# A change to a kernel

A Trainium2 kernel in raw Bass. Each change is traced through the code before it is run; then its result is given, and at the end why.

## The inputs

From the reference program:

~~~python
D_MODEL = 1024
BATCH = 1
SEQ = 256
DEPTH = 2
N_HEADS = 8
HEAD_DIM = 64
QK_WIDTH = 2 * N_HEADS * HEAD_DIM
V_WIDTH = N_HEADS * 2 * HEAD_DIM
Q_BLOCK = 128
ATTN_SCALE = HEAD_DIM ** -0.5
CONV_WIDTH = 31
D_FF = 3584
N_EXPERTS = 8
TOP_K = 2
PLE_DIM = 256
N_EVEN = (DEPTH + 1) // 2
N_ODD = DEPTH // 2
NORM_EPS = 1e-6
LN_EPS = 1e-5
kernel_name = 'hybrid_diffattn_conformer_moe_ple'
~~~

The reference program's inputs, by name, type and shape:

~~~text
x: float32 [1, 256, 1024]
p: float32 [2, 1, 256, 256]
mix_norm_g: float32 [2, 1024]
ffn_norm_g: float32 [2, 1024]
attn_w_qkv: float32 [1, 1024, 3072]
attn_w_o: float32 [1, 1024, 1024]
attn_g_q: float32 [1, 2, 64]
attn_g_k: float32 [1, 2, 64]
attn_lam_q1: float32 [1, 64]
attn_lam_k1: float32 [1, 64]
attn_lam_q2: float32 [1, 64]
attn_lam_k2: float32 [1, 64]
attn_g_sub: float32 [1, 128]
conv_w_pw1: float32 [1, 1024, 2048]
conv_b_pw1: float32 [1, 2048]
conv_w_dw: float32 [1, 31, 1024]
conv_b_dw: float32 [1, 1024]
conv_ln_g: float32 [1, 1024]
conv_ln_b: float32 [1, 1024]
conv_w_pw2: float32 [1, 1024, 1024]
conv_b_pw2: float32 [1, 1024]
ffn_w_gate: float32 [1, 1024, 3584]
ffn_w_up: float32 [1, 1024, 3584]
ffn_w_down: float32 [1, 3584, 1024]
moe_w_router: float32 [1, 1024, 8]
moe_b_router: float32 [1, 8]
moe_w_gate: float32 [1, 8, 1024, 3584]
moe_w_up: float32 [1, 8, 1024, 3584]
moe_w_down: float32 [1, 8, 3584, 1024]
ple_w_proj: float32 [2, 256, 1024]
ple_norm_g: float32 [2, 1024]
ple_gate_norm_g: float32 [2, 1024]
ple_w_gate: float32 [2, 1024, 1024]
~~~

## The kernel

This version passes the check below. Parts that the changes do not touch are left out, as marked.

~~~python
from contextlib import ExitStack
import concourse.bass as bass
from concourse import mybir
F32 = mybir.dt.float32
F32R = mybir.dt.float32r
I32 = mybir.dt.int32
ACT = mybir.ActivationFunctionType
ALU = mybir.AluOpType
AX = mybir.AxisListType.X
P = 128
CW = 512
UNIT = 2 * CW
# ... lines 13 to 15 left out
CG = 32
RING = 14
SPLIT = 4
def program(nc, x, p, mix_norm_g, ffn_norm_g, attn_w_qkv, attn_w_o, attn_g_q, attn_g_k,
# ... lines 20 to 24 left out
    _, S, D = x.shape
    T = S // P
    KT = D // P
    FF = ffn_w_gate.shape[2]
    STEPS = FF // CW
# ... lines 30 to 32 left out
    TAPS = conv_w_dw.shape[1]
    NQKV = attn_w_qkv.shape[2] // CW
    NO = D // CW
    LIGHT = P // 2
# ... lines 37 to 39 left out
    EXTRA = P // 4
# ... lines 41 to 52 left out
    U_FFN = U_WO + 4 * NO
    JOB = 3 * STEPS * 4
    U_PROJ0 = U_FFN + JOB - 4
# ... lines 56 to 64 stand in the diff
    wpw1, wpw2 = conv_w_pw1[0], conv_w_pw2[0]
    with ExitStack() as ctx:
        def sb(name, shape, dt=F32, to=ctx):
# ... lines 68 to 74 stand in the diff
        ident = sb("identity", [P, P])
        iota = sb("iota", [P, P])
        ones = sb("ones", [P, P])
        vecs = sb("column_vectors", [P, 96])
        small = sb("small", [P, 160])
        rbias = sb("router_bias", [P, NE])
# ... lines 81 to 89 stand in the diff
            ("lambda_vectors", [P, 4, HD], F32), ("stacked_identity", [P, CG], F32))
# ... lines 91 to 97 stand in the diff
        ahi, alo = overlay(("act_hi", [P, KT, S], F32R), ("act_lo", [P, KT, S], F32R))
        prob, amix, amixT, ident_r, mask_r = overlay(("prob", [P, 3, 2, 3 * P], F32), ("mixed_prob", [P, 2, 3 * P], F32),
# ... lines 100 to 106 left out
        sg, hid, hThi, hTlo, ysb, sel, selg, selT = overlay(
            ("silu_gate", [P, T, CW], F32), ("hidden", [P, T, CW], F32),
            ("hidden_T_hi", [P, T, CW], F32R), ("hidden_T_lo", [P, T, CW], F32R),
            ("expert_out", [P, D], F32), ("one_hot", [P, T, P], F32),
            ("one_hot_gated", [P, T, P], F32), ("one_hot_gated_T", [P, S], F32))
        _, hTf, _, selgl, _, hidl, sell = overlay(
            ("before_hidden_T", [P, 2 * T * CW], F32), ("hidden_T", [P, 4, P], F32),
# ... lines 114 to 120 stand in the diff
        sg_row, hid_row, hThi_row, hTlo_row = row_of(sg), row_of(hid), row_of(hThi), row_of(hTlo)
        cT, cy, csq = overlay(("conv_in_T", [P, KT, TAPS + S], F32), ("conv_out_T", [P, KT, S], F32),
                              ("conv_square", [P, KT, S], F32))
        emb, _, sgm, gbc, pThi, pTlo = overlay(
            ("embedding", [P, T, D], F32), ("beside_hidden_T", [P, D], F32), ("gate_sigmoid", [P, T, CW], F32),
# ... lines 126 to 135 stand in the diff
        def w4(b):
            at = W4_AT + b % 4 * TAPG * P
            return shared[:, at:at + TAPG * P].rearrange("p (k n) -> p k n", k=TAPG)
        ps = ctx.enter_context(nc.psum_tensor("psum", [P, 8, CW], F32))
# ... lines 140 to 154 left out
        piece_in = [sem(f"piece_in{i}") for i in range(RING)]
        hi_done = sem("hi_done")
        lo_done = sem("lo_done")
        unit_used = sem("unit_used")
# ... lines 159 to 164 left out
        g_in = sem("g_in")
# ... lines 166 to 176 left out
        x_half = sem("x_half")
# ... lines 178 to 184 left out
        alo_done = sem("alo_done")
# ... lines 186 to 208 left out
        pT_ready = sem("pT_ready")
        pThi_done = sem("pThi_done")
        pTlo_done = sem("pTlo_done")
        e_sq = sem("e_sq")
        e_std = sem("e_std")
        e_done = sem("e_done")
# ... lines 215 to 238 left out
        hf_done = sem("h_rows_done")
        sel_done = sem("one_hot_done")
        rows_ready = sem("gathered_rows_ready")
# ... lines 242 to 267 left out
        y_done = sem("y_done")
        sc_ready = sem("scatter_ready")
        sc_done = sem("scatter_added")
        scl_ready = sem("extra_scatter_ready")
        scl_done = sem("extra_scatter_added")
# ... lines 273 to 278 stand in the diff
            if s == 3:
                return slice(f * P, (f + 1) * P)
            at = f // 2 * 2 * P
            return slice(at + f % 2, at + 2 * P, 2)
        def after(n, per, j):
            return n if j is None else j * per + n
# ... lines 285 to 292 left out
        BGATE = [0, 16, 48, 64]
        BUP = [8, 24, 56, 68]
        BDOWN = [32, 40, 72, 80]
        HALF = BGATE[2]
# ... lines 297 to 300 left out
            def to(self, n):
                while self.next < n:
                    self.one(self.next, self.j)
                    self.next += 1
# ... lines 305 to 315 left out
        def raw(u):
            return ring[:, (u // 2) % RING, (u % 2) * UNIT:(u % 2 + 1) * UNIT]
# ... lines 318 to 325 left out
        def _(sp):
            def load(piece, src, j, kt=4):
                slot = piece % RING
                if piece >= RING:
                    sp.wait_ge(lo_done, after(2 * (piece - RING) + 2, JOB, j))
                dst = ring[:, slot, :].rearrange("p (t n) -> p t n", t=kt)
                sp.dma_start(dst, src).then_inc(piece_in[slot], 16)
# ... lines 333 to 336 left out
            def feed_forward(first, wg, wu, wd, j=None, proj=None):
                def rows(at, s):
# ... lines 339 to 369 left out
            def rows(at, wd, s, j):
# ... lines 371 to 374 left out
            def expert(first, wg, wu, wd, j=None):
                for s in range(3):
                    wide(first + GATE[s] // 2, wg, s, j)
                    if s:
                        rows(first + DOWN[s - 1] // 2, wd, s - 1, j)
                    wide(first + UP[s] // 2, wu, s, j)
                columns(first + GATE[3] // 2, wg, STEPS - 1, j)
                columns(first + UP[3] // 2, wu, STEPS - 1, j)
                rows(first + DOWN[2] // 2, wd, 2, j)
                rows(first + DOWN[3] // 2, wd, 3, j)
            def big_half(h, wg, wu, wd):
                first, j = U_MOE // 2, 1 + h
# ... lines 387 to 403 left out
            sp.wait_ge(consts_in, 16 * N_CONSTS)
# ... lines 405 to 408 left out
            feed_forward(U_FFN // 2, ffn_w_gate[0], ffn_w_up[0], ffn_w_down[0],
                         proj=ple_w_proj[0])
            for c in range(NO):
                columns((U_GATE0 + 4 * c) // 2, ple_w_gate[0], c)
            for i, c in enumerate((0, 2, 1, 3)):
# ... lines 414 to 419 stand in the diff
            def weights_of(column):
                e = sp.snap(sp.value_load(jtab[0:1, column], min_val=0, max_val=NE - 1))
                return [w[0, bass.ds(e, 1), :, :].rearrange("a k n -> (a k) n")
                        for w in (moe_w_gate, moe_w_up, moe_w_down)]
            big = weights_of(slice(1, 2))
            big_half(0, *big)
            expert((U_MOE + HALF) // 2, *weights_of(slice(2, 3)), 1)
# ... lines 427 to 434 stand in the diff
                for t in range(T):
                    sp.wait_ge(out_ready, T * c + t + 1)
                    sp.dma_start(out[0, t * P:(t + 1) * P, c * CW:(c + 1) * CW],
                                 xres[:, t, c * CW:(c + 1) * CW]).then_inc(stored, 16)
            sp.wait_ge(stored, 16 * NO * T)
        @block.gpsimd
        def _(pool):
# ... lines 442 to 453 left out
            for i, src in enumerate((attn_lam_q1, attn_lam_k1, attn_lam_q2, attn_lam_k2)):
                pool.dma_start(lamv[:, i, :], src.broadcast_to([P, HD])).then_inc(late_in, 16)
            pool.dma_start(wr[:, :, :], moe_w_router[0].rearrange("(t p) e -> p t e", p=P)).then_inc(late_in, 16)
            pool.dma_start(rbias[:, :], moe_b_router.broadcast_to([P, NE])).then_inc(late_in, 16)
# ... lines 458 to 474 stand in the diff
                pe.wait_ge(lo_done, after(u + 1, JOB, j))
            def three(dst, ahi_, alo_, bhi_, blo_, first, last, **kw):
                pe.matmul(dst, ahi_, bhi_, start=first, stop=False, **kw)
                pe.matmul(dst, ahi_, blo_, start=False, stop=False, **kw)
                return pe.matmul(dst, alo_, bhi_, start=False, stop=last, **kw)
            def linear_unit(u, i, banks, tiles, j=None, ah=ahi, al=alo):
                wait_unit(u, j)
                s = u % SPLIT
                for k in range(2):
                    kt = 2 * i + k
                    cols = slice(k * CW, (k + 1) * CW)
                    for t in range(tiles):
                        rows = slice(t * P, (t + 1) * P)
# ... lines 488 to 490 left out
            def linear_tiles(first, banks, j):
                for t in range(T):
                    rows = slice(t * P, (t + 1) * P)
# ... lines 494 to 515 left out
            def x_transpose(update, half, banks=4):
                pe.wait_ge(x_half, 2 * (update - 1) + half + 1)
                transpose_half(xres, half, banks)
            def linear(u0, c0, chunks, stage, update=None):
                for c in range(chunks):
                    if c0 + c >= 2:
                        pe.wait_ge(chunk_free, c0 + c - 1)
                    for i in range(4):
# ... lines 524 to 529 stand in the diff
                pe.wait_ge(h_done, after(n, STEPS, i))
# ... lines 531 to 535 left out
            def down(u, n, s, tiles, j, i, side=lambda place: None):
                pe.wait_ge(hTlo_done, after(n, STEPS, i))
# ... lines 538 to 655 left out
            def p_transpose(i, bank):
                pe.wait_ge(p_in, 32 + 16 * i)
                for k in range(2):
                    for t in range(T):
# ... lines 660 to 680 stand in the diff
                    pe.wait_ge(alo_done, 8 + 2)
                    p_transpose(0, 4)
# ... lines 683 to 694 stand in the diff
            def gate(u_gate, stage, j, late, banks=4, last=False):
                for c in range(NO):
                    if last and c == NO - 1:
                        linear_tiles(u_gate + 4 * c, banks + 2 * c, j)
                        break
                    for n in range(4):
                        if c == 0:
                            pe.wait_ge(alo_done, 4 * stage + max(n, 1) + 1)
# ... lines 703 to 736 left out
            for ch in range(KT):
# ... lines 738 to 741 left out
                for k in range(TAPG):
                    for g in range(4):
                        rows = slice(g * CG, (g + 1) * CG)
# ... lines 745 to 750 left out
            for b in range(KT):
                pe.wait_ge(csq_done, b // 2 + 1)
# ... lines 753 to 761 stand in the diff
                        last = pe.matmul(ps[:, 0, 2 * t * NE:2 * (t + 1) * NE], a[:, kt, rows], wr2[:, kt, :],
# ... lines 763 to 768 stand in the diff
            pe.matmul(ps[:, 1, NE:2 * NE], ones[:, :], m[:, 0, :], start=False, stop=True,
# ... lines 770 to 773 left out
            def gather_rows(slots, bank):
                if slots == LIGHT:
                    for t in range(T):
                        for half in range(2):
                            last = pe.matmul(ps[half * LIGHT:(half + 1) * LIGHT, bank, :], sel[:, t, 0:LIGHT],
                                             hrow[:, t, half * CW:(half + 1) * CW], start=t == 0, stop=t == T - 1)
                    last.then_inc(rows_ready, 2)
                else:
                    for half in range(2):
                        for t in range(T):
                            last = pe.matmul(ps[:, bank + half, :], sel[:, t, :], hrow[:, t, half * CW:(half + 1) * CW],
                                             start=t == 0, stop=t == T - 1)
                        last.then_inc(rows_ready, 1)
            def gather_transpose(slots, bank, n, j):
                for half in range(1 if slots == LIGHT else 2):
                    pe.wait_ge(rows_done, after(n + (2 if slots == LIGHT else half + 1), 2, j))
                    for k in range(4):
# ... lines 791 to 800 stand in the diff
                for t in range(T):
                    last = pe.transpose(ps[:, bank, t * P:(t + 1) * P], selg[:, t, :], ident[:, :])
                last.then_inc(selT_ready, 1)
            def next_rows(j, slots, bank=6):
                pe.wait_ge(selT_done, j + 1)
                pe.wait_ge(sel_done, j + 2)
                gather_rows(slots, bank)
# ... lines 808 to 815 stand in the diff
                    return GROUPS + BETWEEN + n if between else after(GROUPS + n, GROUPS, j)
                def wait_raw(u):
                    slot = (u // 2) % RING
                    pe.wait_ge(piece_in[slot],
# ... lines 820 to 834 left out
                def light_linear(unit, s, bank, middle=None):
                    for i in range(UNITS[s]):
# ... lines 837 to 842 left out
                        if s == 0 and unit == GATE[0] and i == 3 and pair is not None:
# ... lines 844 to 848 left out
                            pe.sem_inc(unit_used, JOB)
# ... lines 850 to 854 left out
                def light_down(s):
                    pe.wait_ge(ghThi_done, step(s + 1))
                    per = UNITS[s] // 2
# ... lines 858 to 868 stand in the diff
                    pe.wait_ge(gsilu_done, step(s))
                    if s == 2 and (last_job or between):
                        pe.wait_ge(selT_done, done + 1)
                    light_linear(GATE[s], s, 0, s - 1 if s else None)
                    if s == 0:
                        pe.wait_ge(sc_done, 4 * done + 4)
# ... lines 875 to 880 stand in the diff
                    next_rows(j, P)
                light_down(2)
                light_transpose(3)
                if not (last_job or between):
                    gather_transpose(P, 6, 2, j)
                light_down(3)
                pe.wait_ge(y_done, 2 * done + 2)
# ... lines 888 to 892 left out
            def small_job(j):
# ... lines 894 to 916 left out
                def small_down(s):
                    pe.wait_ge(ghTlo_done, step(s + 1))
                    for kt in range(UNITS[s]):
# ... lines 920 to 922 left out
                        rows = slice(kt * P, (kt + 1) * P)
# ... lines 924 to 941 left out
            def big_half(h):
# ... lines 943 to 1012 left out
                def down_section(s):
                    pe.wait_ge(ghTlo_done, GROUPS + seen + s + 1)
                    def main(kt):
                        rows = slice(kt * P, (kt + 1) * P)
# ... lines 1017 to 1082 left out
            def big_extra_scatter():
                pe.wait_ge(yl_done, 1)
                pe.wait_ge(y_done, 6)
                for half in range(2):
# ... lines 1087 to 1093 stand in the diff
            big_extra_scatter()
            pe.wait_ge(tab_done, 1)
            pairs, last = job_counts(pe)
# ... lines 1097 to 1107 stand in the diff
        @block.scalar
        def _(act):
            def split_hi(u, j):
                act.wait_ge(piece_in[(u // 2) % RING],
                            after(16 * (u // 2 // RING + 1), 16 * (JOB // 2 // RING), j))
                if u >= SPLIT:
                    act.wait_ge(unit_used, after(u - SPLIT + 1, JOB, j))
                act.activation(whi[:, u % SPLIT, :], raw(u), ACT.Copy).then_inc(hi_done, 1)
            split = Splitter(split_hi)
            own = Order(act, act_seq)
            rows = [(V_MIX, mix_norm_g, 16), (V_FFN, ffn_norm_g, 16), (V_PLEG, ple_gate_norm_g, 16),
                    (V_BPW1, conv_b_pw1, 16), (V_BDW, conv_b_dw, 8), (V_LNG, conv_ln_g, 8),
                    (V_LNB, conv_ln_b, 8)]
            for at, src, n in rows:
                act.dma_start(kT[at:at + n, 0, 0:P], src.rearrange("l (c n) -> (l c) n", n=P)
                              ).then_inc(consts_in, 16)
# ... lines 1124 to 1133 stand in the diff
                act.activation(std, ssum, ACT.Sqrt, bias=eps, scale=1.0 / D).then_inc(std_done, 1)
            def hi_half(tp, half, gain, banks=4):
# ... lines 1136 to 1161 left out
            for c in range(NQKV):
                q = U_QKV + 4 * c + 3
                pair = ps[:, 2 * (c % 2):2 * (c % 2) + 2, :]
# ... lines 1165 to 1251 left out
            act.wait_ge(pT_ready, 1)
            act.activation(pThi[:, :, :], ps[:, 4, :].rearrange("p (k n) -> p k n", k=2),
                           ACT.Copy).then_inc(pThi_done, 1)
# ... lines 1255 to 1262 stand in the diff
                                         ACT.Square, accum_out=hsq[:, t:t + 1])
                own.step(ins)
                act.activation(hstd[:, 0:2], hsq[:, 0:2], ACT.Sqrt, bias=eps, scale=1.0 / D).then_inc(e_std, 1)
            def gate_sigmoid(i, c, q, j, banks=4):
# ... lines 1267 to 1269 left out
                for t in range(T):
                    if by_tile and t == 0:
                        act.wait_ge(tile_done, 1)
                    elif by_tile or t == 0:
                        act.wait_ge(unit_used, after(q + 1, JOB, j))
# ... lines 1275 to 1278 left out
            square_half(2, 0)
            hi_half(12, 0, vec(V_PLEG))
            split.to(q + 4)
            square_half(2, 1)
# ... lines 1283 to 1289 stand in the diff
            split.to(q + 4)
            gate_sigmoid(0, 0, q, None)
            split.to(q + 6)
            square_half(3, 0)
# ... lines 1294 to 1329 left out
            for b in range(4):
                act.wait_ge(cent_done, b + 1)
                act.activation(csq[:, 2 * b:2 * b + 2, :], cy[:, 2 * b:2 * b + 2, :],
                               ACT.Square).then_inc(csq_done, 1)
            act.wait_ge(var_ready, 1)
            act.activation(xn[:, 0, CW:CW + S], ps[:, 3, 0:S], ACT.Sqrt, bias=lneps,
                           scale=1.0 / D).then_inc(cstd_done, 1)
            for b in range(KT):
                act.wait_ge(cn_done, b // 2 + 1)
                act.activation(csq[:, b, :], cy[:, b, :], ACT.Silu, bias=vecs[:, V_LNB + b:V_LNB + b + 1],
                               scale=vecs[:, V_LNG + b:V_LNG + b + 1]).then_inc(cs_done, 1)
# ... lines 1341 to 1347 stand in the diff
            hi_half(20, 1, vec(V_FFN + KT))
            root(4)
            act.wait_ge(r_step, 1)
            act.activation(small[:, 140:142], small[:, 138:140], ACT.Exp).then_inc(r_step, 1)
            def gather_hi(n, j):
                for b in range(2):
                    act.wait_ge(xe_ready, after(n + b + 1, 2, j))
                    act.activation(xehi[:, 4 * b:4 * b + 4, :],
                                   ps[:, 6 + b, :].rearrange("p (k n) -> p k n", k=4),
                                   ACT.Copy).then_inc(xehi_done, 1)
            def rows_copy(slots, bank, n, j):
                if slots == LIGHT:
                    act.wait_ge(rows_ready, after(n + 2, 2, j))
                    act.activation(rows_g[:, 0, :], ps[:, bank, :], ACT.Copy).then_inc(rows_done, 2)
                else:
                    for half in range(2):
                        act.wait_ge(rows_ready, after(n + half + 1, 2, j))
                        act.activation(rows_g[:, half, :], ps[:, bank + half, :], ACT.Copy).then_inc(rows_done, 1)
            def gather_light(n, j, bank=7, last_alone=False):
                act.wait_ge(xe_ready, after(n + 2, 2, j))
# ... lines 1368 to 1379 stand in the diff
                def hidden_T(s):
                    act.wait_ge(ghT_ready, step(s + 1))
                    n = UNITS[s] // 2
                    act.activation(hTf[:, 0:n, :], ps[:, 2, 0:n * P].rearrange("p (f n) -> p f n", f=n),
                                   ACT.Copy).then_inc(ghThi_done, 1)
                act.sem_inc(hi_done, JOB)
                for s in range(GROUPS):
                    if s:
                        hidden_T(s - 1)
                    cols = UNITS[s] * HW // 4
                    act.wait_ge(lo_done, after(first + GATE[s] + UNITS[s], JOB, unit_job))
                    act.wait_ge(gh_done, step(s))
                    act.activation(sg_row[:, 0:cols], ps[:, 0, 0:cols], ACT.Silu).then_inc(gsilu_done, 1)
                    if s == 1:
                        act.wait_ge(selT_ready, done + 1)
                        act.activation(selT[:, :], ps[:, 2 if last_job else 6, 0:S], ACT.Copy).then_inc(selT_done, 1)
                if not (last_job or between):
                    rows_copy(P, 6, 2, j)
# ... lines 1398 to 1403 stand in the diff
                act.wait_ge(lo_done, after(first + JOB, JOB, unit_job))
                act.activation(ysb[:, 0:CW], ps[:, 3, :], ACT.Copy).then_inc(y_done, 2)
                if not last_job:
                    split.to(split.next + 2)
# ... lines 1408 to 1438 left out
            def big_half(h):
# ... lines 1440 to 1483 left out
                rows_copy(LIGHT, 1, 2, 1 + h)
                split.to(U_MOE + BDOWN[two] + 4)
                small_hi(two)
                extra_T(two)
# ... lines 1488 to 1494 stand in the diff
            act.wait_ge(unit_used, U_MOE + 3 * JOB)
            for half in range(2):
                act.activation(ysb[:, half * CW:(half + 1) * CW], ps[:, 4 + half, :],
                               ACT.Copy).then_inc(y_done, 1)
            act.wait_ge(tab_done, 1)
            pairs, last = job_counts(act)
# ... lines 1501 to 1519 stand in the diff
            for c in range(NO):
                split.to(U_END)
                gate_sigmoid(1, c, U_GATE1 + 4 * c + 3, last, 0)
        @block.vector
        def _(dve):
            def split_lo(u, j):
                dve.wait_ge(hi_done, after(u + 1, JOB, j))
                dve.tensor_tensor(wlo[:, u % SPLIT, :], raw(u), whi[:, u % SPLIT, :].bitcast(F32),
# ... lines 1528 to 1536 stand in the diff
                dve.wait_ge(ssq_a, 2 * r)
# ... lines 1538 to 1580 left out
            for c in range(NQKV):
                q = U_QKV + 4 * c + 3
                pair = ps[:, 2 * (c % 2):2 * (c % 2) + 2, :]
# ... lines 1584 to 1676 left out
            def feed_forward(u0, n0, j, job):
# ... lines 1678 to 1703 left out
                dve.wait_ge(unit_used, after(u, JOB, j))
# ... lines 1705 to 1708 left out
            dve.wait_ge(pThi_done, 1)
            dve.tensor_tensor(pTlo[:, :, :], ps[:, 4, :].rearrange("p (k n) -> p k n", k=2),
# ... lines 1711 to 1717 stand in the diff
                    dve.wait_ge(g_in, 32)
                for t in range(T):
                    n = own.add(dve.scalar_tensor_tensor(
                        emb[:, t, :], ps[:, banks + 2 * t:banks + 2 * t + 2, :].rearrange("p b n -> p (b n)"),
# ... lines 1722 to 1728 stand in the diff
                    own.step(dve.tensor_tensor(emb[:, t, cols], emb[:, t, cols], sgm[:, t, :], ALU.mult))
                    if t == T - 1:
                        dve.sem_inc(chunk_free, 1)
                    ins = dve.tensor_tensor(xres[:, t, cols], xres[:, t, cols], emb[:, t, cols], ALU.add)
                    if i:
                        ins.then_inc(out_ready, 1)
                    else:
                        n = own.add(ins)
                if not i:
                    own.wait(n)
                    dve.sem_inc(x_half, 1)
                    dve.wait_ge(x_half, 2 * (r - 1) + c + 1)
# ... lines 1741 to 1813 left out
            for b in range(4):
                pair = cy[:, 2 * b:2 * b + 2, :]
# ... lines 1816 to 1822 left out
            for b in range(4):
                dve.wait_ge(ahi_done, 20 + b + 1)
                dve.tensor_tensor(alo[:, 2 * b:2 * b + 2, :], csq[:, 2 * b:2 * b + 2, :],
                                  ahi[:, 2 * b:2 * b + 2, :].bitcast(F32), ALU.subtract).then_inc(alo_done, 1)
# ... lines 1827 to 1831 left out
            q = U_PW2 + 3
            split.to(q + 4)
            add_half(0, q, 0, 4)
# ... lines 1835 to 1841 stand in the diff
            square_half(4, 1)
            lo_half(6, 1, vec(V_FFN + KT))
            root(4)
            dve.wait_ge(g_in, 16)
            for t in range(T):
                dve.scalar_tensor_tensor(hrow[:, t, :], xres[:, t, :], rstd[:, t:t + 1], ysb[:, :],
                                         ALU.mult, ALU.mult).then_inc(hf_done, 1)
# ... lines 1849 to 1909 left out
            keymax, entries, over, pairs, need = (few[:, i:i + 1] for i in range(5))
# ... lines 1911 to 1974 left out
            for i, (_, dst) in enumerate(rows_of):
                n = own.add(dve.reduce_sum(dst, grid(1 + i), AX))
            own.wait(n)
            n = own.add(dve.tensor_scalar(jpos[:, :, 1:NCOL], jpos[:, :, 1:NCOL], -FAR, None, ALU.add))
# ... lines 1979 to 1984 stand in the diff
                    dve.tensor_tensor(xelo[:, 4 * b:4 * b + 4, :],
                                      ps[:, 6 + b, :].rearrange("p (k n) -> p k n", k=4),
                                      xehi[:, 4 * b:4 * b + 4, :].bitcast(F32),
                                      ALU.subtract).then_inc(xelo_done, 1)
            dve.sem_inc(sc_done, 4)
            dve.sem_inc(gh_done, GROUPS)
            dve.sem_inc(ghTlo_done, GROUPS)
# ... lines 1992 to 1994 left out
            def scatter_add(j, banks):
                for k in range(4):
                    half, t = (k % 2, k // 2) if banks[0] in (1, 4) else (k // 2, k % 2)
                    dve.wait_ge(sc_ready, 4 * j + k + 1)
# ... lines 1999 to 2005 stand in the diff
                dve.sem_inc(ghTlo_done, GROUPS)
                for s in range(GROUPS):
                    cols = UNITS[s] * HW // 4
                    dve.wait_ge(gsilu_done, step(s + 1))
                    dve.wait_ge(lo_done, after(first + UP[s] + UNITS[s], JOB, unit_job))
                    dve.wait_ge(ghT_ready, step(s))
                    dve.tensor_tensor(hid_row[:, 0:cols], sg_row[:, 0:cols], ps[:, 1, 0:cols],
                                      ALU.mult).then_inc(gh_done, 1)
                    if s == 2:
                        following()
                if gathered is not None:
                    gather_lo(gathered)
                if not between:
                    dve.wait_ge(lo_done, after(first + JOB, JOB, unit_job))
# ... lines 2020 to 2092 left out
            def big_extra_scatter():
# ... lines 2094 to 2096 left out
                for q in range(NQ):
                    rows = slice(q * EXTRA, (q + 1) * EXTRA)
# ... lines 2099 to 2126 left out
            pairs, last = job_counts(dve)
            with dve.Fori(0, pairs) as i:
# ... lines 2129 to 2132 left out
                split.j, split.next = 2 * i + 4, U_MOE
                split.to(U_MOE + 2)
                scatter_add(j, (4, 5, 3, 2))
# ... lines 2136 to 2146 stand in the diff
                dve.wait_ge(sc_ready, 4 * last + (2 * half + 2))
                cols = xres[:, :, half * CW:(half + 1) * CW]
                dve.tensor_tensor(cols, cols, ps[:, 2 * half:2 * half + 2, :], ALU.add).then_inc(x_half, 1)
            split.next = U_GATE1
            for half in range(2):
                split.to(U_GATE1 + half + 1)
                lo_half(7, half, vec(V_PLEG + KT), 0)
# ... lines 2154 to 2165 stand in the diff
          "conv_w_pw2", "conv_b_pw2", "ffn_w_gate", "ffn_w_up", "ffn_w_down",
          "moe_w_router", "moe_b_router", "moe_w_gate", "moe_w_up", "moe_w_down",
          "ple_w_proj", "ple_norm_g", "ple_gate_norm_g", "ple_w_gate"]
# ... lines 2169 to 2182 left out
~~~

## The check

Each version is built for the chip and then run in the instruction-level simulator with its race detector on. The run must end, and the outputs must be finite and agree with the reference within bounds. A version can fail by a data race, a semaphore race, a deadlock, NaN or inf, wrong values, a read of memory that it has not written, or a refusal by the build. The simulator fills memory that was never written with NaN and refuses most reads of bytes that still belong to an earlier tile.

## Change 1, to the kernel above

~~~diff
--- before.py
+++ after.py
@@ -56,9 +56,9 @@
     U_GATE0 = U_FFN + JOB + 2
     U_PW1 = U_GATE0 + 4 * NO
     U_PW2 = U_PW1 + 16
-    U_MOE = U_PW2 + 4 * NO
-    U_PROJ1 = U_MOE
-    U_GATE1 = U_PROJ1 + 2 + JOB
+    U_PROJ1 = U_PW2 + 4 * NO
+    U_MOE = U_PROJ1 + 2
+    U_GATE1 = U_MOE + JOB
     U_END = U_GATE1 + 4 * NO
     C_QKV, C_WO, C_GATE0, C_PW1, C_PW2, C_GATE1 = 0, 6, 8, 10, 14, 16
     wqkv, wo = attn_w_qkv[0], attn_w_o[0]
@@ -68,7 +68,11 @@
             return to.enter_context(nc.sbuf_tensor(name, shape, dt))
         def sem(name):
             return ctx.enter_context(nc.semaphore(name))
+        def overlay(*specs):
+            with ExitStack() as phase:
+                return [sb(name, shape, dt, phase) for name, shape, dt in specs]
         ring = sb("weight_ring", [P, RING, 2 * UNIT])
+        emb1, = overlay(("embedding_1", [P, T, D], F32))
         whi = sb("weight_hi", [P, SPLIT, UNIT], F32R)
         wlo = sb("weight_lo", [P, SPLIT, UNIT], F32R)
         xres = sb("residual", [P, T, D])
@@ -81,9 +85,6 @@
         jpos = sb("job_positions", [P, T, NCOL])
         jgate = sb("job_gates", [P, T, NCOL])
         jtab = sb("job_table", [1, NCOL + 2], I32)
-        def overlay(*specs):
-            with ExitStack() as phase:
-                return [sb(name, shape, dt, phase) for name, shape, dt in specs]
         taps, mask, upper, wr, wr2, lamv, ident4 = overlay(
             ("conv_taps", [P, KT * TAPG * 4], F32), ("causal_mask", [P, P], F32), ("strict_upper", [P, P], F32),
             ("router_raw", [P, KT, NE], F32), ("router_hi_lo", [P, KT, 2 * NE], F32R),
@@ -91,7 +92,6 @@
         xel, sgl, hTl, selTl = overlay(
             ("extra_act", [P, KT, EXTRA], F32), ("extra_silu", [P, HW], F32), ("extra_hidden_T", [P, 2, P], F32),
             ("extra_one_hot_T", [P, S], F32))
-        pnat1, pTlo1 = overlay(("p_rows_1", [P, T, 2 * P], F32), ("p_T_lo_1", [P, 2, S], F32R))
         sb("late_region", [P, 2 * HW + KT * EXTRA + S])
         hrow, = overlay(("h_rows", [P, T, D], F32))
         xn = sb("normed", [P, T, D])
@@ -114,7 +114,8 @@
             ("between", [P, 2 * T * CW - 4 * P + CW], F32), ("extra_one_hot_gated", [P, T, P], F32),
             ("behind", [P, CW - T * P + 2 * T * P + S], F32),
             ("extra_hidden", [P, HW], F32), ("extra_one_hot", [P, T, EXTRA], F32))
-        _, pThi1 = overlay(("before_p_T_hi_1", [P, 2 * T * CW + 4 * P], F32), ("p_T_hi_1", [P, 2, S], F32R))
+        _, pT1, pnat1 = overlay(("before_p_T_1", [P, KT // 2 * (TAPS + S) + 4], F32), ("p_T_1", [P, 2, S], F32),
+                                ("p_rows_1", [P, T, 2 * P], F32))
         _, scratch = overlay(("before_scratch", [P, 2 * T * CW], F32), ("table_scratch", [P, 2 * T * CW], F32))
         xe = sg[:, 1, :].rearrange("p (k n) -> p k n", k=KT)
         row_of = lambda v: v[:, :, :].rearrange("p t n -> p (t n)")
@@ -126,10 +127,11 @@
             ("norm_row", [P, D], F32), ("p_T_hi", [P, 2, S], F32R), ("p_T_lo", [P, 2, S], F32R))
         _, pnat = overlay(("before_p_rows", [P, 5 * D], F32), ("p_rows", [P, T, 2 * P], F32))
         sb("stage_region", [P, KT * (TAPS + S) + 2 * KT * S])
-        X4_PIECE = U_MOE // 2 + 2
+        X4_PIECE = U_MOE // 2 + 1
         X4W = 4 * (TAPG - 1) + S
         X4_SLOT = X4_PIECE % RING
         assert X4_SLOT + 7 <= RING
+        kept = nc.dram_tensor("kept_embedding_1", [P, T * D], F32).ap()
         shared = ring[:, X4_SLOT:X4_SLOT + 7, :].rearrange("p s n -> p (s n)")
         x4 = shared[:, 0:KT * 4 * X4W].rearrange("p (b g n) -> p b g n", b=KT, g=4)
         W4_AT = KT * 4 * X4W
@@ -273,6 +275,9 @@
         dve_seq = sem("dve_seq")
         act_seq = sem("act_seq")
         tile_done = sem("gate_tile_done")
+        emb1_ready = sem("embedding_1_ready")
+        emb1_saved = sem("embedding_1_saved")
+        emb1_in = sem("embedding_1_in")
         out_ready = sem("out_ready")
         stored = sem("stored")
         def row_tile(f, s):
@@ -414,6 +419,7 @@
                 columns((U_PW1 + 4 * i) // 2, wpw1, c)
             for c in range(NO):
                 columns((U_PW2 + 4 * c) // 2, wpw2, c)
+            load(U_PROJ1 // 2, ple_w_proj[1].rearrange("(t p) n -> p t n", p=P), None, 2)
             expert(U_MOE // 2, moe_w_gate[0, 0], moe_w_up[0, 0], moe_w_down[0, 0])
             sp.wait_ge(tab_done, 1)
             _, last = job_counts(sp)
@@ -427,8 +433,10 @@
             big_half(1, *big)
             with sp.Fori(3, last) as j:
                 expert(U_MOE // 2, *weights_of(bass.ds(j, 1)), j)
-            load(U_PROJ1 // 2, ple_w_proj[1].rearrange("(t p) n -> p t n", p=P), last, 2)
-            expert(U_PROJ1 // 2 + 1, *weights_of(bass.ds(last, 1)), last)
+            expert(U_MOE // 2, *weights_of(bass.ds(last, 1)), last)
+            sp.wait_ge(emb1_saved, 16)
+            sp.wait_ge(rows_ready, after(2, 2, last))
+            sp.dma_start(xn[:, :, :], kept.rearrange("p (t n) -> p t n", t=T)).then_inc(emb1_in, 16)
             for c in range(NO):
                 columns((U_GATE1 + 4 * c) // 2, ple_w_gate[1], c, last)
             for c in range(NO):
@@ -458,17 +466,18 @@
             def embedding_inputs(i):
                 pool.dma_start((pnat, pnat1)[i][:, :, :], p[i, 0].rearrange("(t p) d -> p t d", p=P)).then_inc(p_in, 16)
                 if i:
-                    pool.wait_ge(x_half, 10)
+                    pool.wait_ge(alo_done, 24)
+                    pool.dma_start(ysb[:, :], ffn_norm_g[1:2, :].broadcast_to([P, D])).then_inc(g_in, 16)
+                    pool.wait_ge(hf_done, T)
                 pool.dma_start(gbc[:, :], ple_norm_g[i:i + 1, :].broadcast_to([P, D])).then_inc((p_in, g_in)[i], 16)
             pool.wait_ge(x_half, 1)
             embedding_inputs(0)
             pool.wait_ge(cn_done, 1)
             pool.dma_start(cT[:, 0:4, 0:2 * P], conv_b_pw2[0:1, :].rearrange("a (c n) -> a c n", c=4)
                            .broadcast_to([P, 4, 2 * P])).then_inc(b_in, 16)
-            pool.wait_ge(alo_done, 24)
-            pool.dma_start(ysb[:, :], ffn_norm_g[1:2, :].broadcast_to([P, D])).then_inc(g_in, 16)
-            pool.wait_ge(sc_ready, 12)
             embedding_inputs(1)
+            pool.wait_ge(e_done, 2)
+            pool.dma_start(kept.rearrange("p (t n) -> p t n", t=T), emb1[:, :, :]).then_inc(emb1_saved, 16)
         @block.tensor
         def _(pe):
             def wait_unit(u, j):
@@ -524,6 +533,8 @@
                         if c == 0:
                             pe.wait_ge(alo_done, 4 * stage + i + 1)
                         linear_unit(u0 + 4 * c + i, i, 2 * ((c0 + c) % 2), T)
+                        if update == 4 and c == 0 and i == 3:
+                            p_transpose(1, 7)
                         if update is not None and c == 1 and i == 1:
                             x_transpose(update, 0)
             def hidden_transpose(n, tiles, i):
@@ -660,21 +671,21 @@
                         last = pe.transpose(ps[:, bank, k * S + t * P:k * S + (t + 1) * P],
                                             (pnat, pnat1)[i][:, t, k * P:(k + 1) * P], ident[:, :])
                 last.then_inc(pT_ready, 1)
-            def p_part(u, j, i, k, t, banks):
+            def p_part(u, j, k, t, banks):
                 wait_unit(u + k, j)
                 s = (u + k) % SPLIT
                 for half in range(2):
                     rows, cols = slice(t * P, (t + 1) * P), slice(half * CW, (half + 1) * CW)
-                    last = three(ps[:, banks + 2 * t + half, :], (pThi, pThi1)[i][:, k, rows],
-                                 (pTlo, pTlo1)[i][:, k, rows],
+                    last = three(ps[:, banks + 2 * t + half, :], pThi[:, k, rows],
+                                 pTlo[:, k, rows],
                                  whi[:, s, cols], wlo[:, s, cols], k == 0, k == 1)
                 return last
-            def p_project(u, j, i, banks):
-                pe.wait_ge(pTlo_done, i + 1)
+            def p_plain(t, half):
                 for k in range(2):
-                    for t in range(T):
-                        last = p_part(u, j, i, k, t, banks)
-                    last.then_inc(unit_used, 1 + i * k * JOB)
+                    pe.wait_ge(piece_in[U_PROJ1 // 2 % RING], 16 * (U_PROJ1 // 2 // RING + 1))
+                    last = pe.matmul(ps[:, 4 + 2 * t + half, :], pT1[:, k, t * P:(t + 1) * P],
+                                     raw(U_PROJ1 + k)[:, half * CW:(half + 1) * CW], start=k == 0, stop=k == 1)
+                return last
             def dense_side(place):
                 if place == -1:
                     x_transpose(1, 1)
@@ -683,12 +694,12 @@
                 if place == STEPS:
                     pe.wait_ge(pTlo_done, 1)
                     pe.wait_ge(silu_done, STEPS)
-                    p_part(U_PROJ0, None, 0, 0, 0, 0)
+                    p_part(U_PROJ0, None, 0, 0, 0)
                 if place == STEPS + 1:
-                    p_part(U_PROJ0, None, 0, 1, 0, 0)
+                    p_part(U_PROJ0, None, 1, 0, 0)
                     pe.wait_ge(hTlo_done, STEPS)
                     for k in range(2):
-                        p_part(U_PROJ0, None, 0, k, 1, 0).then_inc(unit_used, 1)
+                        p_part(U_PROJ0, None, k, 1, 0).then_inc(unit_used, 1)
                 if place == STEPS + 4:
                     x_transpose(2, 0)
             feed_forward(U_FFN, 0, None, None, dense_side, gap=2)
@@ -753,9 +764,12 @@
                 last = pe.matmul(ps[:, 3, 0:S], ones[:, :], csq[:, b, :], start=b == 0, stop=b == KT - 1)
             last.then_inc(var_ready, 1)
             linear(U_PW2, C_PW2, NO, 5, update=4)
+            pe.wait_ge(pThi_done, 2)
             x_transpose(4, 1)
             for kt in range(KT):
                 pe.wait_ge(alo_done, 24 + kt // 2 + 1)
+                if kt == KT // 2 - 1:
+                    p_plain(0, 0)
                 for t in range(T):
                     rows = slice(t * P, (t + 1) * P)
                     for a in (ahi, alo):
@@ -763,6 +777,8 @@
                                          start=kt == 0 and t == 0 and a is ahi, stop=kt == KT - 1 and a is alo,
                                          skip_group_check=True)
             last.then_inc(log_ready, 1)
+            p_plain(0, 1)
+            p_plain(1, 0)
             pe.wait_ge(rm_done, 1)
             m = small[:, 112:128].rearrange("p (t e) -> p t e", t=T)
             pe.matmul(ps[:, 1, 0:2 * NE], upper[:, :], m, start=True, stop=False, skip_group_check=True)
@@ -791,10 +807,13 @@
                         last = pe.transpose(ps[:, bank + half, k * P:(k + 1) * P],
                                             rows_g[:, half, k * P:(k + 1) * P], ident[:, :])
                     last.then_inc(xe_ready, 2 if slots == LIGHT else 1)
+            p_plain(1, 1).then_inc(emb1_ready, 1)
+            pe.sem_inc(lo_done, 2)
+            pe.sem_inc(unit_used, 2)
             pe.wait_ge(hf_done, T)
             pe.wait_ge(sel_done, 1)
-            gather_rows(LIGHT, 6)
-            gather_transpose(LIGHT, 7, 0, None)
+            gather_rows(LIGHT, 2)
+            gather_transpose(LIGHT, 2, 0, None)
             pe.sem_inc(ghT_ready, GROUPS)
             def select_transpose(j, bank=6):
                 pe.wait_ge(selg_done, j + 1)
@@ -808,8 +827,8 @@
             def full_scatter(half, t):
                 pe.matmul(ps[:, 2 + 2 * half + t, :], selT[:, t * P:(t + 1) * P],
                           ysb[:, half * CW:(half + 1) * CW], start=True, stop=True).then_inc(sc_ready, 1)
-            def light_job(j, last_job=False, pair=None, between=False):
-                first = U_MOE + (HALF if between else 2 if last_job else 0)
+            def light_job(j, last_job=False, pair=None, between=False, embedding=False):
+                first = U_MOE + (HALF if between else 0)
                 unit_job, done = (1, 1) if between else (j, j)
                 halves = [slice(half * LIGHT, (half + 1) * LIGHT) for half in range(2)]
                 def step(n):
@@ -858,11 +877,7 @@
                     for kt in range(UNITS[s]):
                         wide_unit(first + DOWN[s] + kt, hTf[:, kt % per, halves[kt // per]], 3,
                                   s == 0 and kt == 0, s == 3 and kt == UNITS[3] - 1)
-                if last_job:
-                    p_transpose(1, 7)
-                    pe.wait_ge(sc_done, 4 * j + 4)
-                    p_project(U_PROJ1, j, 1, 4)
-                elif pair is None:
+                if pair is None:
                     pe.sem_inc(unit_used, JOB)
                 pe.wait_ge(xe_done, j + 2)
                 for s in range(GROUPS):
@@ -875,6 +890,8 @@
                     if s in (1, 2):
                         light_down(s - 1)
                     if s == 1:
+                        if embedding:
+                            pe.wait_ge(e_done, 2)
                         select_transpose(done, 2 if last_job else 6)
                     light_linear(UP[s], s, 1)
                 if not (last_job or between):
@@ -1087,7 +1104,7 @@
                     for t in range(T):
                         pe.matmul(ps[:, 2 + 2 * half + t, :], selTl[:, t * P:(t + 1) * P],
                                   hid_row[:, half * CW:(half + 1) * CW], start=True, stop=True).then_inc(scl_ready, 1)
-            light_job(0)
+            light_job(0, embedding=True)
             big_half(0)
             light_job(2, between=True)
             big_half(1)
@@ -1097,11 +1114,7 @@
             with pe.Fori(0, pairs) as i:
                 light_job(2 * i + 3, pair=i)
                 small_job(2 * i + 4)
-            for half in range(2):
-                pe.wait_ge(y_done, 4 * pairs + (half + 5))
-                for t in range(T):
-                    full_scatter(half, t)
-            light_job(last, last_job=True)
+            light_job(last, last_job=True, pair=pairs)
             for half in range(2):
                 x_transpose(5, half, 0)
             gate(U_GATE1, 7, last, lambda c: None, 0, last=True)
@@ -1124,10 +1137,10 @@
             for at, src in ((V_GQ, attn_g_q), (V_GK, attn_g_k)):
                 act.dma_start(kT[at:at + 1, 0, 0:P], src.rearrange("l c n -> l (c n)")).then_inc(consts_in, 16)
             act.dma_start(kT[V_GSUB:V_GSUB + 1, 0, 0:P], attn_g_sub).then_inc(consts_in, 16)
-            def square_half(r, half):
+            def square_half(r, half, into=xn):
                 act.wait_ge(x_half, 2 * (r - 1) + half + 1)
                 cols = slice(half * CW, (half + 1) * CW)
-                act.activation(xn[:, 0, cols], xres[:, 0, cols], ACT.Square,
+                act.activation(into[:, 0, cols], xres[:, 0, cols], ACT.Square,
                                accum_out=ssq[:, 2 * half:2 * half + 1]).then_inc(ssq_a, 1)
             def root(r):
                 act.wait_ge(sum_done, r)
@@ -1255,8 +1268,7 @@
             root(1)
             act.wait_ge(rstd_done, 1)
             feed_forward(U_FFN, 0, None, None)
-            def embed_root(i, u_proj, j, banks=0, squares=emb):
-                act.wait_ge(unit_used, after(u_proj + 2, JOB, j))
+            def embed_root(banks=0, squares=emb):
                 for t in range(T):
                     ins = act.activation(squares[:, t, :],
                                          ps[:, banks + 2 * t:banks + 2 * t + 2, :].rearrange("p b n -> p (b n)"),
@@ -1283,7 +1295,8 @@
             split.to(q + 5)
             hi_half(12, 1, vec(V_PLEG))
             root(2)
-            embed_root(0, U_PROJ0, None)
+            act.wait_ge(unit_used, U_PROJ0 + 2)
+            embed_root()
             split.to(q + 6)
             act.wait_ge(rstd_done, 2)
             q = U_GATE0 + 3
@@ -1341,7 +1354,12 @@
                 if b % 2:
                     act.wait_ge(cs_done, b + 1)
                     act.activation(ahi[:, b - 1:b + 1, :], csq[:, b - 1:b + 1, :], ACT.Copy).then_inc(ahi_done, 1)
-            split.to(U_MOE)
+            split.to(U_PW2 + 6)
+            act.wait_ge(pT_ready, 2)
+            act.activation(pT1[:, :, :], ps[:, 7, :].rearrange("p (k n) -> p k n", k=2), ACT.Copy).then_inc(pThi_done, 1)
+            split.to(U_PROJ1)
+            act.sem_inc(hi_done, 2)
+            split.next = U_MOE
             square_half(4, 0)
             hi_half(20, 0, vec(V_FFN + KT))
             square_half(4, 1)
@@ -1368,12 +1386,14 @@
                 act.activation(xe.rearrange("p (h k) n -> p k h n", h=2),
                                ps[:, bank, :].rearrange("p (k h n) -> p k h n", k=4, h=2),
                                ACT.Copy).then_inc(xe_done, 1 if last_alone else 2)
-            rows_copy(LIGHT, 6, 0, None)
-            gather_light(0, None)
+            rows_copy(LIGHT, 2, 0, None)
+            gather_light(0, None, 2)
+            act.wait_ge(emb1_ready, 1)
+            embed_root(4, emb1)
             act.sem_inc(gsilu_done, GROUPS)
             act.sem_inc(ghThi_done, GROUPS)
-            def light_job(j, last_job=False, between=False):
-                first = U_MOE + (HALF if between else 2 if last_job else 0)
+            def light_job(j, last_job=False, between=False, embedding=False):
+                first = U_MOE + (HALF if between else 0)
                 unit_job, done = (1, 1) if between else (j, j)
                 def step(n):
                     return GROUPS + BETWEEN + n if between else after(GROUPS + n, GROUPS, j)
@@ -1398,6 +1418,8 @@
                 hidden_T(3)
                 if not (last_job or between):
                     gather_hi(2, j)
+                if embedding:
+                    act.wait_ge(emb1_saved, 16)
                 if not last_job:
                     split.j, split.next = (2, U_MOE + HALF) if between else (j + 1, U_MOE)
                     split.to(split.next + 2)
@@ -1488,7 +1510,7 @@
                 gather_light(2, 1 + h, 0, last_alone=h == 1)
                 split.to(U_MOE + BDOWN[two] + UNITS[two])
                 act.wait_ge(big_lo_done, BDOWN[two] + UNITS[two])
-            light_job(0)
+            light_job(0, embedding=True)
             big_half(0)
             light_job(2, between=True)
             big_half(1)
@@ -1501,19 +1523,14 @@
             with act.Fori(0, pairs) as i:
                 light_job(2 * i + 3)
                 small_job(2 * i + 4)
-            act.wait_ge(pT_ready, 2)
-            act.activation(pThi1[:, :, :], ps[:, 7, :].rearrange("p (k n) -> p k n", k=2),
-                           ACT.Copy).then_inc(pThi_done, 1)
-            split.j, split.next = last, U_PROJ1
-            split.to(U_PROJ1 + 2)
-            embed_root(1, U_PROJ1, last, 4, xn)
+            split.j = last
             light_job(last, last_job=True)
             split.next = U_GATE1
             split.to(U_GATE1 + 3)
             for half in range(2):
                 hi_half(24, half, vec(V_PLEG + KT), 0)
             for half in range(2):
-                square_half(5, half)
+                square_half(5, half, emb)
             split.to(U_GATE1 + 4)
             root(5)
             act.wait_ge(rstd_done, 5)
@@ -1528,9 +1545,9 @@
                                   ALU.subtract).then_inc(lo_done, 1)
             split = Splitter(split_lo)
             own = Order(dve, dve_seq)
-            def square_half(r, half):
+            def square_half(r, half, into=xn):
                 cols = slice(half * CW, (half + 1) * CW)
-                dve.tensor_tensor_reduce(out=xn[:, 1, cols], in0=xres[:, 1, cols], in1=xres[:, 1, cols],
+                dve.tensor_tensor_reduce(out=into[:, 1, cols], in0=xres[:, 1, cols], in1=xres[:, 1, cols],
                                          scale=1.0, scalar=0.0, op0=ALU.mult, op1=ALU.add,
                                          accum_out=ssq[:, 2 * half + 1:2 * half + 2]).then_inc(ssq_d, 1)
             def root(r):
@@ -1711,7 +1728,7 @@
                               pThi[:, :, :].bitcast(F32), ALU.subtract).then_inc(pTlo_done, 1)
             root(1)
             feed_forward(U_FFN, 0, None, None)
-            def embed_norm(i, banks=0):
+            def embed_norm(i, banks=0, emb=emb):
                 dve.wait_ge(e_std, i + 1)
                 own.step(dve.reciprocal(hrstd[:, 0:2], hstd[:, 0:2]))
                 if i:
@@ -1722,7 +1739,7 @@
                         hrstd[:, t:t + 1], gbc[:, :], ALU.mult, ALU.mult))
                 own.wait(n)
                 dve.sem_inc(e_done, 1)
-            def gated_add(i, c, r):
+            def gated_add(i, c, r, emb=emb):
                 cols = slice(c * CW, (c + 1) * CW)
                 for t in range(T):
                     dve.wait_ge(sgm_done, 4 * i + 2 * c + t + 1)
@@ -1835,7 +1852,7 @@
             dve.sem_inc(chunk_free, 1)
             square_half(4, 0)
             q += 4
-            split.to(U_MOE)
+            split.to(U_PROJ1)
             lo_half(6, 0, vec(V_FFN + KT))
             add_half(1, q, 2, 4)
             dve.sem_inc(chunk_free, 1)
@@ -1979,6 +1996,7 @@
             own.step(dve.tensor_copy(jtab[0:1, :], trow[0:1, :]))
             dve.sem_inc(tab_done, 1)
             own.wait(n)
+            embed_norm(1, 4, emb1)
             def gather_lo(seen):
                 for b in range(2):
                     dve.wait_ge(xehi_done, seen + (b + 1))
@@ -1999,7 +2017,7 @@
                     cols = xres[:, t, half * CW:(half + 1) * CW]
                     dve.tensor_tensor(cols, cols, ps[:, banks[k], :], ALU.add).then_inc(sc_done, 1)
             def light_job(j, following, gathered=None, last_job=False, between=False):
-                first = U_MOE + (HALF if between else 2 if last_job else 0)
+                first = U_MOE + (HALF if between else 0)
                 unit_job = 1 if between else j
                 def step(n):
                     return GROUPS + BETWEEN + n if between else after(GROUPS + n, GROUPS, j)
@@ -2136,11 +2154,7 @@
                 split.to(U_MOE + 4)
                 small_job(2 * i + 4)
             scatter_add(2 * pairs + 2, (2, 3, 4, 5))
-            dve.wait_ge(pThi_done, 2)
-            dve.tensor_tensor(pTlo1[:, :, :], ps[:, 7, :].rearrange("p (k n) -> p k n", k=2),
-                              pThi1[:, :, :].bitcast(F32), ALU.subtract).then_inc(pTlo_done, 1)
-            split.j, split.next = last, U_PROJ1
-            split.to(U_PROJ1 + 2)
+            split.j = last
             one_hot_gated(bass.ds(last, 1), LIGHT)
             light_job(last, lambda: None, last_job=True)
             for half in range(2):
@@ -2154,12 +2168,12 @@
             split.to(U_GATE1 + 4)
             dve.wait_ge(x_half, 10)
             for half in range(2):
-                square_half(5, half)
+                square_half(5, half, emb)
             root(5)
-            embed_norm(1, 4)
+            dve.wait_ge(emb1_in, 16)
             for c in range(NO):
                 split.to(U_END)
-                gated_add(1, c, 6)
+                gated_add(1, c, 6, xn)
 INPUTS = ["x", "p", "mix_norm_g", "ffn_norm_g", "attn_w_qkv", "attn_w_o", "attn_g_q", "attn_g_k",
           "attn_lam_q1", "attn_lam_k1", "attn_lam_q2", "attn_lam_k2", "attn_g_sub",
           "conv_w_pw1", "conv_b_pw1", "conv_w_dw", "conv_b_dw", "conv_ln_g", "conv_ln_b",
~~~

### Trace

1. Hunks in diff order.
 - Units: `U_PROJ1` moves ahead of `U_MOE`; `U_GATE1 = U_MOE + JOB`.
 - Buffers: `emb1` is overlaid on `whi`. `pT1` and `pnat1` move into the stage region; `pThi1` and `pTlo1` go. `X4_PIECE` becomes `U_MOE // 2 + 1`; DRAM `kept` and three semaphores are new.
 - SP: loads the projection before expert 0; later waits `emb1_saved` and `rows_ready`, then loads `xn` from `kept`.
 - Pool: `pnat1`, `ysb`, `gbc` in a new order, then the store of `emb1`.
 - PE: `p_transpose(1, 7)` inside the `U_PW2` linear, `p_plain` into banks 4 to 7, increments of `lo_done` and `unit_used`, first gather in bank 2, `e_done` wait in job 0, last job with `pair=pairs`.
 - ACT: `pT1` copy, `hi_done` +2, `embed_root(4, emb1)`, wait on `emb1_saved`, final squares into `emb`.
 - DVE: `embed_norm(1, 4, emb1)` after the tables, final gate from `xn`.

2. Ring numbering. Let R be piece `U_PROJ1 // 2`. Formerly `U_MOE // 2 + 2` was R+2; now `U_MOE // 2` is R+1 and `X4_PIECE` is again R+2. JOB = 3·7·4 = 84 units = 42 pieces = 3·14, so each job still returns to the same slots. The old last-job offset of 2 goes consistently from `first` on PE, ACT and DVE. The numbering closes.

3. Does the stage layout collide? `cT` holds 8·287 = 2296 words. `pT1` starts at 4·287+4 = 1152 and ends at 1664; `pnat1` ends at 2176, before `cy` at 2296. The bias DMA into `cT[:, 0:4, 0:256]` ends at 3·287+256 = 1117. `cn_done` comes after the variance of all conv outputs, so the conv inputs in channels 4 to 7 have been consumed. `table_scratch` starts at 2048 and overlaps the tail of `pnat1`, but the PE reads of `pnat1` precede `log_ready`. No overlap is live.

4. Bank 7. `p_transpose(1, 7)` waits `p_in` 48, which is 32 from the first inputs plus 16 from `pnat1`. It follows `alo_done` 4·5+3+1 = 24, so the conv stage is through. ACT copies bank 7 after `pT_ready` 2, and `pe.wait_ge(pThi_done, 2)` stands before `x_transpose(4, 1)`. Both the bank reuse and the `pT1` write before `p_plain` are ordered.

5. Banks 4 to 7 for `p_plain`. `p_plain(0, 0)` stands at kt = 3, after the wait for `alo_done` 28, at the last pair of its first two pairs: kt // 2 + 1 = 2 gives 26 in fact, not 28. That covers half 0, hence bank 4. The later pieces, banks 5, 6 and 7, follow the kt = 7 wait for 28. Half 1 of the transposes has then been read. Job 0's bank 6 transpose waits `e_done` 2, after both ACT and DVE have read the projection. The first gather has moved to bank 2, and the same-bank transpose waits `rows_done`.

6. `emb1`. Its 2·1024·4 = 8192 bytes cover `whi` slots 0 and 1. The last PE readers of `whi` are the `U_PW2` matmuls, earlier in PE order than `emb1_ready`. DVE writes after `e_std` 2; Pool stores after `e_done` 2; ACT next writes `whi` only after `emb1_saved` 16. Light jobs use raw weights. This alias closes.

7. `ysb` and `gbc` both start at word 4096. The first load gives `g_in` 16, DVE builds `hrow`, Pool waits `hf_done` T, and the second load gives 32, for which `embed_norm` waits. Two increments are never in flight together. Job 0's write of `ysb` is downstream of PE's `e_done` wait.

8. `xn` aliases `hrow`. Gathers for jobs 0 to last give 2·(last+1) = 2·last+2 increments, exactly `after(2, 2, last)`, each attached to a matmul. The reload follows the last `hrow` read. The final squares now go to `emb`, words 0 to 2047, once the last job's users are done.

9. Last job. The removed waits on `y_done` and the four `full_scatter` calls have a counterpart in the `pair is not None` branch; its body is partly left out. `pe.wait_ge(sc_done, 4 * done + 4)` keeps bank 2 from reuse. `unit_used` formerly gained JOB through `p_project`; the left-out pair branch prints `pe.sem_inc(unit_used, JOB)`.

10. Who releases the projection's ring slot? DVE stops at `split.to(U_PROJ1)`, so `lo_done` stands at `U_PROJ1` = 2R. SP's rule is `sp.wait_ge(lo_done, ... 2 * (piece - RING) + 2)`. Piece R+14, which takes the same slot, waits for 2R+2. Earlier pieces ask at most 2(R-1)+2 = 2R, already reached. The missing two come from:
`p_plain(1, 1).then_inc(emb1_ready, 1)`
`pe.sem_inc(lo_done, 2)`.

11. Does that increment mean the slot has been read? `p_plain(1, 1)` reads `raw(U_PROJ1)` and `raw(U_PROJ1 + 1)`, both halves of slot R % 14. Its completion is attached only to `emb1_ready`, which ACT awaits and SP does not. The PSUM page of the Trainium skill says a standalone sequencer increment waits only for earlier instructions to be dispatched, and that the completion increment belongs on the producing matmul. No wait by PE on `emb1_ready` and no drain stands between the lines.

12. Is another order available? SP reaches piece R+14 inside expert 0, which has 42 pieces (R+1 to R+42), so the load exists. Its printed conditions are only `lo_done`; `emb1_saved` is waited much later. Job 0's own increments of `lo_done` come after PE's +2 and are not needed. Elsewhere DVE does `own.wait(n)` before `dve.sem_inc(e_done, 1)`, so the kernel itself separates increment from completion. Thus the DMA write of slot R % 14 and the final fp32 matmul reads are unordered. Real DMA latency may hide it; a detector working on ordering need not.

13. Weighing. Numbering, aliases, banks and the `xn` reload are closed by named lines. The one access left open is the ring refill against the last projection matmuls, released by a detached PE increment. The values would probably be right. The forecast is a data race on that ring slot, with doubt over how strictly `pe.sem_inc` is treated as non-completion.

Verdict before the run: it fails with a data race (chance of passing: 45 in 100).

### Result

The version failed with a semaphore race.

~~~text
SemaphoreRace: DVE (I-10485) waits for semaphore $114 hi_done >= 147, which can be met by Activation (I-8594) (incremented it to 147) and also by Activation (I-8606) (incremented it to 152): on hardware the wait may pass after either.
~~~

## Trying a fix

DVE's `split_lo` waits `u + 1`, so 147 is unit 146, `U_PW2 + 4`, and I-8594 is its split activation. `U_PROJ1` is 150: I-8606 is the change's `act.sem_inc(hi_done, 2)`, from 150 to 152. That standalone increment waits for dispatch only. The last `split_hi` waits `unit_used` 146, which covers units through 145, so neither DVE's wait nor the activations it counts are known finished. The increment must come after all 150 counted completions: waiting for `hi_done` at `U_PROJ1` just before it gives that, for waits 148 to 150 too. The same slip, found in step 11, stands at `pe.sem_inc(lo_done, 2)`: it releases the ring slot without the completion of `p_plain(1, 1)`, so PE must first wait for `emb1_ready`.

~~~diff
--- before.py
+++ after.py
@@ -809,4 +809,5 @@
                     last.then_inc(xe_ready, 2 if slots == LIGHT else 1)
             p_plain(1, 1).then_inc(emb1_ready, 1)
+            pe.wait_ge(emb1_ready, 1)
             pe.sem_inc(lo_done, 2)
             pe.sem_inc(unit_used, 2)
@@ -1359,4 +1360,5 @@
             act.activation(pT1[:, :, :], ps[:, 7, :].rearrange("p (k n) -> p k n", k=2), ACT.Copy).then_inc(pThi_done, 1)
             split.to(U_PROJ1)
+            act.wait_ge(hi_done, U_PROJ1)
             act.sem_inc(hi_done, 2)
             split.next = U_MOE
~~~

Both increments now follow the completions they stand for, and no count changes. Neither wait should deadlock: 150 comes from ACT's own activations already issued, and `emb1_ready` from PE's preceding matmul. The SP refill is ordered after the last projection read. The remaining risk is a second fault hidden by the first, in the left-out `pair` branch, the DVE splitter's next unit after `U_PROJ1`, or one of the moved buffers; that keeps the chance moderate. Chance of passing: 76 in 100.

The patched version passed the check.

The run confirms that the two waits together pass the check; neither was run alone, nor was the patch run on a chip. It cures the fault and keeps the change, giving up only ACT's and PE's freedom to run past work still unfinished. An increment ordered after DVE's waits up to 150 would be safe as well, since it would then also follow the 150 completions that they count.

## Why change 1 failed

The deciding rule, settled from the tools' source: an increment that a `>=` wait did not count is safe if it is ordered after the wait, or after the increments that the wait counted. Before the change the next bare increment of `hi_done` was `act.sem_inc(hi_done, JOB)` in job 0, behind the `x_half` waits of `square_half`. That DVE raises the second of these in `add_half(1, q, 2, 4)`, after its `split.to(U_MOE)`, rests on left-out lines. A chip could subtract a `whi` slot not yet written; no chip run shows it.

The trace in hindsight. Step 1 lists "`hi_done` +2", but no later step visits it. Step 13 then calls the ring refill "the one access left open", which is false: this increment was unchecked. The printed `split_lo` wait, `split_hi`'s attached increment and the bare increment after `split.to(U_PROJ1)` showed the race. Step 12 even noted `own.wait(n)` before DVE's bare increment, without applying that test to ACT.

Steps 10 to 12 found the same mechanism on PE, at `pe.sem_inc(lo_done, 2)`. The message does not report it, and no run shows whether the check would object to it alone. By the PSUM page that fault was real too, and in the patched version the wait for `emb1_ready` closes it. Yet the forecast named a data race on the ring slot, while the run gave a semaphore race on `hi_done`.

Step 9 calls the `pair` branch left out, yet says that it prints the `unit_used` increment. The condition and that line are printed; lines 844 to 848 between them are left out. Step 5's "28" for kt = 3 is wrong, as it says itself: 26.

To carry over. When a change adds an increment to a counting semaphore that other instructions also increment, list every `>=` wait that does not count the new one, and find what orders it behind that wait or behind the increments that the wait counts.
